# A change to a kernel

A Trainium2 kernel in raw Bass. Each change is traced through the code before it is run; then its result is given, and at the end why.

## The inputs

From the reference program:

~~~python
D_MODEL = 1024
BATCH = 1
SEQ = 1024
DEPTH = 1
N_MIXERS = 2
N_HGRN_LAYERS = (DEPTH + N_MIXERS - 1) // N_MIXERS
N_ATTN_LAYERS = (DEPTH - 1 + N_MIXERS - 1) // N_MIXERS
HGRN_HEAD_DIM = 128
HGRN_HEADS = D_MODEL // HGRN_HEAD_DIM
HGRN_CHUNK = 64
ATTN_HEADS = 16
ATTN_HEAD_DIM = D_MODEL // ATTN_HEADS
DILATED_GROUPS = ((128, 1), (512, 4), (2048, 16))
N_GROUPS = len(DILATED_GROUPS)
ATTN_BLOCK = 128
MLP_HIDDEN = 4 * D_MODEL
NORM_EPS = 1e-6
MIX_WIDTH = D_MODEL
CONV_WIDTH = MIX_WIDTH // 2
CONV_GROUPS = 8
CONV_K = 3
RET_WIDTH = MIX_WIDTH - CONV_WIDTH
RET_HEADS = 4
RET_HEAD_DIM = RET_WIDTH // RET_HEADS
RET_CHUNK = 128
ROPE_BASE = 10000.0
D_FF = 4 * D_MODEL
IN_COLS = 3 * CONV_WIDTH + 4 * RET_WIDTH
_drawn_inputs = setup_inputs
def setup_inputs(seed=0):
    out = dict(first_inputs(seed))
    for name, value in second_inputs(seed + 1).items():
        if name != "x":
            out[name + "_2"] = value
    return out
def setup_inputs(seed=0):
    import zlib
    import numpy as np
    out = dict(_drawn_inputs(seed))
    spreads = {}
    factors = {'hgrn_out_norm': 3.254, 'ret_norm_g_2': 3.215, 'norm_mlp': 2.721, 'conv_norm_g_2': 2.883}
    for name, (base, spread) in spreads.items():
        noise = np.random.default_rng([zlib.crc32(name.encode()), seed]).standard_normal(out[name].shape)
        drawn = base * np.exp(spread * noise) if base else spread * noise
        out[name] = __import__('jax').numpy.asarray(drawn.astype(out[name].dtype))
    for name, factor in factors.items():
        out[name] = (out[name] * factor).astype(out[name].dtype)
    return out
~~~

## The kernel

This version passes the check below. Parts that the changes do not touch are left out, as marked.

~~~python
from contextlib import ExitStack
import numpy as np
import concourse.bass as bass
from concourse import mybir
ALU = mybir.AluOpType
ACT = mybir.ActivationFunctionType
F32 = mybir.dt.float32
F32R = mybir.dt.float32r
U8 = mybir.dt.uint8
P = 128
D = 1024
S = 1024
KT = D // P
HALF = 512
NH = S // HALF
BLK = 128
NB = S // BLK
EPS = 1e-6
FF = 4 * D
WINO = 4
# ... lines 21 to 23 left out
HEADS1 = D // P
HEADS2 = 4
CONV_TILES = 4
# ... lines 27 to 36 left out
X_WINO = 4
# ... lines 38 to 45 left out
U_G2 = U_IN2 + 3 * HEADS2
U_CONV = U_G2 + HEADS2
# ... lines 48 to 54 stand in the diff
T_NORM0 = 0
T_HGRN = T_NORM0 + 2
T_HGRN2 = T_HGRN + len(HG_NEWER)
# ... lines 58 to 60 left out
T_RET = T_NORM2 + 4
# ... lines 62 to 76 stand in the diff
        at -= len(RET_ORDER) - 2
# ... lines 78 to 87 left out
    n, stride, first = step
# ... lines 89 to 91 left out
def earlier_uses(step, back=0):
    if isinstance(step, int):
        return (step + back) // 2
    n, stride, first = step
# ... lines 96 to 98 left out
def build(nc, stream, x_t, gains, conv_w, lower_bound, head_rows, head_scalars, rope, ident_in, ones_in, masks_in, x_park, op_park, out_t):
    with ExitStack() as ctx:
        cursor = [(nc.sbuf_base + 2047) // 2048 * 2048]
        def place(name, shape, dtype=F32, at=None):
            size = int(np.prod(shape[1:])) * (1 if dtype == U8 else 4)
            if at is None:
                at = cursor[0]
                cursor[0] += (size + 31) // 32 * 32
            return nc.alloc_sbuf_tensor_at(name, shape, dtype, offset=at)
# ... lines 108 to 113 left out
        KB = 1024
        at_x, at_r0, at_r1 = room(32 * KB), room(88 * KB), room(64 * KB)
# ... lines 116 to 124 left out
        inv_rms = place("inv_rms", [P, S], at=at_inv)
# ... lines 126 to 129 left out
        conv_u = place("conv_u", [P, S + 2], at=at_sum)
        at_work = at_r0 + 64 * KB
        work = place("work", [P, 4, HALF], at=at_work)
        o_keep = place("o_keep", [P, S], at=at_work)
        o_sq = place("o_sq", [P, S], at=at_work + 4 * KB)
        wide_rms = place("conv_rms", [P, NB, P], at=at_work + 4 * KB)
        sig = place("sig", [P, NH, HALF], at=at_sig)
        sq_sum_g = place("sq_sum_g", [P, NH, HALF], at=at_inv)
        masks_f32 = place("masks_f32", [P, 2, LEVELS - 1, BLK], at=at_r1)
        ident = place("ident", [P, P])
        ones = place("ones", [P, 3])
        gain = place("gain", [P, 9, KT])
        lb = place("lb", [P, 5, KT])
        cw = place("cw", [P, 3, CONV_TILES])
        tok_rms = place("tok_rms", [P, 2, NB, 2])
        G_MIX1, G_MLP1, G_MIX2, G_MLP2, G_FINAL, G_OUT1, G_OUT2, G_END1, G_END1_MIX2 = range(9)
        ho = place("hgrn_o", [P, KT, S], at=at_r1)
# ... lines 147 to 153 stand in the diff
        b = a + 4 * KB
        for n in range(1, LEVELS):
            h_d.append(place(f"hgrn_decay{2 ** n}", [P, S >> n], at=b))
            b += max((S >> n) * 4, 32)
        h_v = place("hgrn_v", [P, NB, P], at=a + 12 * KB)
        h_k_t = place("hgrn_k_t", [P, NB, P], at=a + 16 * KB)
        h_state = place("hgrn_state", [P, NB, P], at=a + 20 * KB)
# ... lines 161 to 178 left out
        for op, m, half in ((B11, 4, 0), (T1, 4, 1), (B21, 6, 0), (B22, 6, 1)):
# ... lines 180 to 195 left out
        r_s = place("ret_scores", [P, NB, BLK], at=a)
        r_k_t = place("ret_k_t", [P, NB, P], at=a + 4 * KB)
        r_v = place("ret_v", [P, NB, P], at=a + 8 * KB)
        r_state = place("ret_state", [P, NB, P], at=a + 12 * KB)
        a = at_r1 + 32 * KB
        r_q = place("ret_q", [P, S], at=a)
        r_k = place("ret_k", [P, S], at=a + 4 * KB)
        r_cos = place("ret_cos", [P, S], at=a + 8 * KB)
# ... lines 204 to 212 stand in the diff
        first_landed = [[sem(f"unit{u}_landed{part}") for part in range(3)] + [w_landed[u]] for u in range(2)]
# ... lines 214 to 223 left out
        evac = sem("evac")
# ... lines 225 to 267 left out
        q_sig, gates, g_sig = sem("q_sig"), sem("gates"), sem("g_sig")
        qk_ready = sem("qk_ready")
        level_mixed = sem("level_mixed")
# ... lines 271 to 302 left out
        early_product = side_ps[:, 0, HALF:S]
# ... lines 304 to 567 left out
        def _(pe):
# ... lines 569 to 608 left out
            def pair_free(step):
                if not (isinstance(step, int) and step < 2):
                    pe.wait_ge(side_taken[step_pair(step)], earlier_uses(step))
                return step_pair(step)
            def taken_from(step):
                pe.wait_ge(side_taken[step_pair(step)], earlier_uses(step, 2))
# ... lines 615 to 618 left out
            def blocks_128(pair, lhs, rhs, n=NB):
                for c in range(n):
# ... lines 621 to 637 stand in the diff
                n = groups.stop - groups.start
                for c in chunks:
                    mm = nc.tensor.matmul(side_ps[:, pair, c * n:(c + 1) * n], squares[:, c * BLK:(c + 1) * BLK],
                                          ones[:, groups], start=True, stop=True)
                if finished:
                    mm.then_inc(side_done, 1)
            def spread(pair, which=0, wide=None, chunks=range(NB)):
                for c in chunks:
                    src = tok_rms[:, which, c, 0:1].to_broadcast([P, P]) if wide is None else wide[:, c]
                    mm = nc.tensor.transpose(side_ps[:, pair, c * BLK:(c + 1) * BLK], src, ident[:])
                mm.then_inc(side_done, 1)
# ... lines 649 to 658 left out
            def stage_start(u, region, count, t_norm, sums_count, roots):
# ... lines 660 to 662 left out
# ... lines 663 to 681 stand in the diff
                                         ap=[[2 * S, P], [S - BLK + size, 2], [2 * size, BLK // (2 * size)],
                                             [1, size]])
                        mm = nc.tensor.matmul(side_ps[:, pair, j * BLK:(j + 1) * BLK], h_mix[:, j], moving,
                                              start=True, stop=True)
                    mm.then_inc(side_done, 1)
                def newer_level(number):
                    if newer:
# ... lines 689 to 721 stand in the diff
                def out_then_fourth_level():
                    out()
                    newer_level(4)
                u = n * 3
# ... lines 726 to 732 stand in the diff
# ... lines 733 to 759 left out
            tiles(0, 0, 0, range(KT - 2, KT), into=early_product).then_inc(prod, 1)
            norm_spread(T_NORM0 + 1, 1)
            hgrn_iteration(0, 0, mid_start=True)
# ... lines 763 to 770 stand in the diff
# ... lines 771 to 844 left out
            def mlp(u0, index, before, h_before, t_norm, count, roots):
# ... lines 846 to 1012 left out
                pe.wait_ge(evac, 2 * u - 4)
# ... lines 1014 to 1017 left out
                pe.wait_ge(evac, 2 * u - 2)
# ... lines 1019 to 1025 left out
            def ret_old(n, name):
# ... lines 1027 to 1041 stand in the diff
                if name == "scores":
                    pe.wait_ge(qk_ready, n + (HEADS1 + 1))
# ... lines 1044 to 1050 stand in the diff
                    if half == 0:
                        pair_free(T_NORM2 + n)
# ... lines 1053 to 1120 left out
        def _(dve):
            def tokens(half):
                return slice(half * HALF, (half + 1) * HALF)
            def bank(slot, half):
                return prod_ps[:, 2 * slot + half]
            def wait_prod(u, half):
                dve.wait_ge(prod, u * 2 + (half + 1))
            def done_step(step):
                dve.wait_ge(side_done, step_number(step) + 1)
                return side_ps[:, step_pair(step)]
            def taken(step):
                return side_taken[step_pair(step)]
# ... lines 1133 to 1141 left out
            def scaled(dst, u, slot, half, product=None):
                wait_prod(u, half)
                nc.vector.tensor_tensor(dst, bank(slot, half) if product is None else product, inv_rms[:, tokens(half)], ALU.mult
                                        ).then_inc(evac, 1)
# ... lines 1146 to 1216 left out
            def normed(roots):
                dve.wait_ge(root_ready, roots)
# ... lines 1219 to 1225 stand in the diff
                project, prev = not gates_now, 1 - par
# ... lines 1227 to 1233 stand in the diff
                    pairs = S // (2 * h)
                    dec = h_d[number - 1][:].rearrange("p (n two) -> p n two", two=2)
                    grown = bass.AP(tensor=h_kq[b], offset=0,
                                    ap=[[2 * S, P], [S + h, 2], [2 * h, pairs], [1, h]])
                    other = bass.AP(tensor=h_d[number - 1], offset=1,
                                    ap=[[2 * pairs, P], [-1, 2], [2, pairs], [0, h]])
                    nc.vector.tensor_tensor(grown, grown, other, ALU.mult).then_inc(level_fed, 1)
# ... lines 1241 to 1247 stand in the diff
                        nc.vector.tensor_tensor(h_s[b][:], scores, ident[:].unsqueeze(1).to_broadcast(
                            [P, NB, BLK]), ALU.mult).then_inc(taken(step), 1)
                    else:
                        h, pairs = 1 << (number - 1), BLK >> number
                        for odd in range(2):
# ... lines 1253 to 1257 left out
                            last = nc.vector.copy_predicated(
                                kept, mask.to_broadcast([P, NB // 2, pairs, h]),
                                new.rearrange("p j (n h) -> p j n h", h=h))
                        last.then_inc(taken(step), 1)
                    dve.drain()
                def newer_level(number):
                    if newer:
                        level(prev, number)
                def group(j):
# ... lines 1267 to 1287 stand in the diff
                            dve.drain()
                def third(j):
                    if gates_now:
                        h = 3 * (n - HEADS1) + j // 2
                        gate_low(h, j % 2, 16 + 2 * h + j % 2 + 1)
                if older:
                    level(par, LEVELS - 1)
                newer_level(0)
                group(0)
                newer_level(1)
                if not gates_now:
                    second(0)
                group(1)
# ... lines 1301 to 1307 stand in the diff
                        dve.drain()
                        last = nc.vector.scalar_tensor_tensor(
                            h_state[:, c + 1], h_state[:, c], h_d[LEVELS - 1][:, c:c + 1], kv[:, c],
                            ALU.mult, ALU.add)
                    last.then_inc(taken(step), 1)
                    dve.drain()
                    dve.sem_inc(states_ready, 1)
                newer_level(2)
# ... lines 1316 to 1325 stand in the diff
                group(2)
# ... lines 1327 to 1339 left out
                if project:
# ... lines 1341 to 1347 stand in the diff
                second(4)
# ... lines 1349 to 1352 left out
            hgrn_iteration(0, 0)
            load_masks()
# ... lines 1355 to 1362 stand in the diff
                gate_take(u0, h, half)
# ... lines 1364 to 1694 left out
            def head_const(table, n, a, b):
                return table[:, n, a:b] if isinstance(n, int) else \
                    table[:, bass.ds(n, 1), a:b].rearrange("p a s -> p (a s)")
            def ret_states(n):
# ... lines 1699 to 1706 left out
                last.then_inc(taken(step), 1)
                dve.drain()
                dve.sem_inc(states_ready, 1)
            def ret_out(n):
                step = ret_step(n, "o")
                nc.vector.tensor_copy(o_keep[:], done_step(step)).then_inc(taken(step), 1)
                dve.drain()
                dve.sem_inc(o_kept, 1)
            def ret_back(n):
                o_at = ro[:, n] if isinstance(n, int) else ro[:, bass.ds(n, 1)].rearrange("p a s -> p (a s)")
                step = ret_step(n, "back")
# ... lines 1718 to 1725 stand in the diff
                    ret_v(n - 1)
                rotated(r_q, u, s0, 0)
# ... lines 1728 to 1741 left out
                if first:
                    nc.vector.tensor_copy(r_rms[:], done_step(T_NORM2 + 3)).then_inc(taken(T_NORM2 + 3), 1)
# ... lines 1744 to 1746 left out
# ... lines 1747 to 1764 stand in the diff
# ... lines 1765 to 1789 left out
            def conv_factor(j):
                t = T_CONV + 2 * j
                nc.vector.tensor_scalar(tok_rms[:, 0].rearrange("p c g -> p (c g)"),
                                        done_step(t)[:, 0:2 * NB], 1.0 / CONV_GROUP, EPS,
                                        ALU.mult, ALU.add).then_inc(taken(t), 1)
                dve.drain()
                nc.vector.reciprocal(tok_rms[:, 0], tok_rms[:, 0]).then_inc(var_ready, 1)
            def conv_widen(j):
                dve.wait_ge(root_ready, HEADS1 + HEADS2 + 4 + j)
# ... lines 1799 to 1801 left out
            def conv_y(j):
                t, tile = T_CONV + 2 * j + 1, HEADS2 + j
                nc.vector.scalar_tensor_tensor(o_keep[:], o_keep[:], gain[:, G_OUT2, tile:tile + 1],
                                               done_step(t), ALU.mult, ALU.mult).then_inc(taken(t), 1)
# ... lines 1806 to 1808 left out
# ... lines 1809 to 1843 stand in the diff
# ... lines 1844 to 1846 left out
            def last_advance(u0):
# ... lines 1848 to 1850 left out
                def take(n):
# ... lines 1852 to 1855 left out
                    nc.vector.tensor_tensor(x_res[:, m, tokens(half)], bank(m % 2, half),
                                            x_res[:, m, tokens(half)], ALU.add).then_inc(evac, 1)
# ... lines 1858 to 1897 left out
        def _(act):
# ... lines 1899 to 1902 left out
            def tokens(half):
                return slice(half * HALF, (half + 1) * HALF)
# ... lines 1905 to 1928 left out
            for half in range(NH):
                act.wait_ge(prod, half + 1)
                nc.scalar.activation(h_v_t[0][:, tokens(half)], prod_ps[:, half], ACT.Copy).then_inc(evac, 1)
            root(1, one_norm)
            act.wait_ge(side_done, T_NORM0 + 2)
            nc.scalar.activation(inv_rms[:, HALF:S], side_ps[:, 1, HALF:S], ACT.Copy).then_inc(half_spread, 1)
            def sigmoid_g(u0, h, half):
                act.wait_ge(evac, 2 * (u0 + h) + half + 1)
                nc.scalar.activation(sig[:, half], g_in[:, half], ACT.Sigmoid).then_inc(g_sig, 1)
            def high_y(h, half, y_before):
                act.wait_ge(y_full, y_before + 2 * h + half + 1)
                nc.scalar.activation(hi[1][:, h, tokens(half)], g_in[:, half], ACT.Copy).then_inc(u_high, 1)
            def squares_o(count):
                act.wait_ge(o_kept, count - HEADS1)
# ... lines 1943 to 1979 stand in the diff
                def newer_gather(number):
                    if newer:
# ... lines 1982 to 2005 stand in the diff
                    root(n, one_norm)
                newer_gather(6)
# ... lines 2008 to 2020 stand in the diff
# ... lines 2021 to 2358 left out
            def last_squares(u0):
                for n, (m, half) in enumerate(LAST_ORDER):
                    act.wait_ge(evac, 2 * u0 + n + 1)
# ... lines 2362 to 2367 left out
    first = ("P1", "P5", "P6", "P2", "P3")
# ... lines 2369 to 2372 left out
def level_masks():
    s, t = np.arange(BLK)[:, None], np.arange(BLK)[None, :]
    out = np.zeros((BLK, 2, LEVELS - 1, BLK), np.float32)
    for n in range(LEVELS - 1):
        h = 1 << n
        mask = (s // (2 * h) == t // (2 * h)) & (s % (2 * h) < h) & (t % (2 * h) >= h)
        out[:, 0, n], out[:, 1, n] = mask, mask.T
    return out
# ... lines 2381 to 2394 stand in the diff
    half = P // 2
# ... lines 2396 to 2402 stand in the diff
    return np.asarray(v).reshape(-1, P).T
def kernel(**inputs):
# ... lines 2405 to 2451 left out
    for g in range(2):
# ... lines 2453 to 2459 stand in the diff
        "head_rows": head_rows,
# ... lines 2461 to 2469 left out
    out_t = nc.dram_tensor("out_t", (KT, P, S), F32, kind="ExternalOutput").ap()
# ... lines 2471 to 2474 stand in the diff
~~~

## The check

Each version is built for the chip and then run in the instruction-level simulator with its race detector on. The run must end, and the outputs must be finite and agree with the reference within bounds. A version can fail by a data race, a semaphore race, a deadlock, NaN or inf, wrong values, a read of memory that it has not written, or a refusal by the build. The simulator fills memory that was never written with NaN and refuses most reads of bytes that still belong to an earlier tile.

## Change 1, to the kernel above

~~~diff
--- before.py
+++ after.py
@@ -48,7 +48,7 @@
 U_OUT2 = U_CONV + 3 * CONV_TILES
 U_MLP2 = U_OUT2 + KT
 UNITS = U_MLP2 + MLP_UNITS[1]
-HG_ORDER = ("v", "L7", "L0", "k", "L1", "kv", "L2", "T", "L3", "o", "L4", "L5", "L6", "back")
+HG_ORDER = ("v", "L7", "L0", "k", "L1", "kv", "L2", "L3", "o", "L4", "L5", "L6", "back")
 HG_NEWER = ("L0", "L1", "L2", "L3", "L4", "L5", "L6")
 HG_OLDER = tuple(x for x in HG_ORDER if x not in HG_NEWER)
 RET_ORDER = ("v", "kv", "o", "scores", "back", "k")
@@ -62,15 +62,18 @@
 T_CONV = T_RET + len(RET_ORDER) * HEADS2
 T_NORM3 = T_CONV + 2 * CONV_TILES
 T_NORM4 = T_NORM3 + 2
-C_DECAY, C_XI = 0, BLK
-C_ZETA, C_CHUNK = 0, 1
-def hgrn_step(n, name):
+C_DECAY, C_XI = 0, 2 * BLK
+C_ZETA, C_CHUNK = 0, 2
+TOKEN_AT = np.arange(S).reshape(NB, BLK)
+TOKEN_AT[1::2] = TOKEN_AT[1::2, ::-1]
+TOKEN_AT = TOKEN_AT.reshape(S)
+def hgrn_step(n, name, i=None, par=0):
     order = HG_ORDER
     if isinstance(n, int):
         order = {1: HG_NEWER, HEADS1 + 1: HG_OLDER}.get(n, HG_ORDER)
         first = T_HGRN if n == 1 else T_HGRN2 + len(HG_ORDER) * (n - 2)
         return first + order.index(name)
-    return n, len(HG_ORDER), T_HGRN2 - 2 * len(HG_ORDER) + order.index(name)
+    return i, 2 * len(HG_ORDER), T_HGRN2 + (par - 2) * len(HG_ORDER) + order.index(name)
 def ret_step(n, name):
     at = RET_ORDER.index(name)
     if name in ("scores", "k"):
@@ -147,7 +150,16 @@
         a = at_r1 + 32 * KB
         h_v_t = [place(f"hgrn_v_t{b}", [P, S], at=a + b * 28 * KB) for b in range(2)]
         h_kq = [place(f"hgrn_kq{b}", [P, 2, S], at=a + 4 * KB + b * 12 * KB) for b in range(2)]
-        h_k, h_q = [t[:, 0] for t in h_kq], [t[:, 1] for t in h_kq]
+        h_side = [[t[:, side] for t in h_kq] for side in range(2)]
+        def h_part(b, query, half=None):
+            first, pairs = (0, NB // 2) if half is None else (half * HALF, NB // 4)
+            even, odd = (S, -S) if query else (0, S)
+            return bass.AP(tensor=h_kq[b], offset=even + first,
+                           ap=[[2 * S, P], [2 * BLK, pairs], [BLK + odd, 2], [1, BLK]])
+        def h_block(b, query, c):
+            return h_kq[b][:, (c + query) % 2, c * BLK:(c + 1) * BLK]
+        def by_chunk(x):
+            return x.rearrange("p (j o t) -> p j o t", o=2, t=BLK)
         h_s = [place(f"hgrn_scores{b}", [P, NB, BLK], at=a + 12 * KB + b * 12 * KB) for b in range(2)]
         a = at_x
         h_d = [place("hgrn_f", [P, S], at=a)]
@@ -204,9 +216,11 @@
         r_sin = place("ret_sin", [P, S], at=a + 12 * KB)
         r_qx = place("ret_q_xi", [P, S], at=a + 16 * KB)
         r_v_t = place("ret_v_t", [P, S], at=a + 20 * KB)
-        r_c = place("ret_rows", [P, HEADS2, 2 * BLK], at=a + 24 * KB)
+        r_c = place("ret_rows", [P, HEADS2, 4 * BLK], at=at_r0 + 72 * KB)
+        conv_c = place("conv_c", [P, S], at=at_r0 + 80 * KB)
+        conv_t = place("conv_taps", [P, S], at=at_r0 + 84 * KB)
         r_rms = place("end1_inv_rms", [P, S], at=a + 28 * KB)
-        r_c1 = place("ret_scalars", [P, HEADS2, 2])
+        r_c1 = place("ret_scalars", [P, HEADS2, 3])
         prod_ps = ctx.enter_context(nc.psum_tensor("prod_ps", [P, 4, HALF], F32))
         side_ps = ctx.enter_context(nc.psum_tensor("side_ps", [P, 2, S], F32))
         w_landed = [sem("w_landed0"), sem("w_landed1")]
@@ -621,17 +635,18 @@
                     mm = nc.tensor.matmul(side_ps[:, pair, c * BLK:(c + 1) * BLK], lhs(c), rhs(c),
                                           start=True, stop=True)
                 mm.then_inc(side_done, 1)
-            def turn(pair, src, chunks=range(NB)):
-                for c in chunks:
-                    mm = nc.tensor.transpose(side_ps[:, pair, c * BLK:(c + 1) * BLK],
-                                             src[:, c * BLK:(c + 1) * BLK], ident[:])
+            def turn(pair, src):
+                for c in range(NB):
+                    mm = nc.tensor.transpose(side_ps[:, pair, c * BLK:(c + 1) * BLK], src(c), ident[:])
                 mm.then_inc(side_done, 1)
+            def block_of(x):
+                return lambda c: x[:, c * BLK:(c + 1) * BLK]
             def outputs(pair, v, scores, state, q):
                 for c in range(NB):
                     dst = side_ps[:, pair, c * BLK:(c + 1) * BLK]
                     mm = nc.tensor.matmul(dst, scores[:, c], v[:, c], start=True, stop=(c == 0))
                     if c > 0:
-                        mm = nc.tensor.matmul(dst, q[:, c * BLK:(c + 1) * BLK], state[:, c],
+                        mm = nc.tensor.matmul(dst, q(c), state[:, c],
                                               start=False, stop=True)
                 mm.then_inc(side_done, 1)
             def sums(pair, squares, groups=slice(0, 1), chunks=range(NB), finished=True):
@@ -663,19 +678,20 @@
                 norm_spread(t_norm + 1, roots)
                 product(u + 1, 1, 0, region)
                 product(u + 1, 1, 1, region)
-            def hgrn_iteration(n, par, mid_start=False):
+            def hgrn_iteration(n, par, mid_start=False, i=None):
                 static = isinstance(n, int)
                 newer, older = not (static and not 1 <= n <= HEADS1), not (static and not 2 <= n <= HEADS1 + 1)
                 prev = 1 - par
+                def step(name):
+                    return hgrn_step(n, name, i, par)
                 def level(number, h, b):
                     if number == 0:
                         pe.wait_ge(qk_ready, h + 1)
-                        pair = pair_free(hgrn_step(n, "L0"))
-                        blocks_128(pair, lambda c: h_k[b][:, c * BLK:(c + 1) * BLK],
-                                   lambda c: h_q[b][:, c * BLK:(c + 1) * BLK])
+                        pair = pair_free(step("L0"))
+                        blocks_128(pair, lambda c: h_block(b, False, c), lambda c: h_block(b, True, c))
                         return
                     pe.wait_ge(level_mixed, h * (LEVELS - 1) + number)
-                    pair = pair_free(hgrn_step(n, f"L{number}"))
+                    pair = pair_free(step(f"L{number}"))
                     size = (1 << number) // 2
                     for j in range(NB // 2):
                         moving = bass.AP(tensor=h_kq[b], offset=(2 * j + 1) * BLK,
@@ -689,33 +705,28 @@
                         level(number, n - 1, prev)
                 def turn_v_and_last_level():
                     if older:
-                        pair = pair_free(hgrn_step(n, "v"))
+                        pair = pair_free(step("v"))
                         pe.wait_ge(evac, n * 6 - 9)
-                        turn(pair, h_v_t[par])
+                        turn(pair, block_of(h_v_t[par]))
                         level(LEVELS - 1, n - 2, par)
                 def turn_k():
                     if older:
                         pe.wait_ge(level_fed, n * LEVELS - LEVELS)
-                        turn(pair_free(hgrn_step(n, "k")), h_k[par])
+                        turn(pair_free(step("k")), lambda c: h_block(par, False, c))
                 def chunk_kv():
                     if older:
-                        taken_from(hgrn_step(n, "v"))
-                        taken_from(hgrn_step(n, "k"))
-                        blocks_128(pair_free(hgrn_step(n, "kv")), lambda c: h_k_t[:, c], lambda c: h_v[:, c], NB - 1)
-                def turn_scores():
-                    if older:
-                        taken_from(hgrn_step(n, "L7"))
-                        turn(pair_free(hgrn_step(n, "T")), h_s[par][:].rearrange("p c t -> p (c t)"),
-                             range(1, NB, 2))
+                        taken_from(step("v"))
+                        taken_from(step("k"))
+                        blocks_128(pair_free(step("kv")), lambda c: h_k_t[:, c], lambda c: h_v[:, c], NB - 1)
                 def out():
                     if older:
                         pe.wait_ge(states_ready, n - 1)
-                        taken_from(hgrn_step(n, "T"))
-                        outputs(pair_free(hgrn_step(n, "o")), h_v, h_s[par], h_state, h_q[par])
+                        taken_from(step("L7"))
+                        outputs(pair_free(step("o")), h_v, h_s[par], h_state, lambda c: h_block(par, True, c))
                 def back():
                     if older:
                         pe.wait_ge(o_normed, n - 1)
-                        turn(pair_free(hgrn_step(n, "back")), o_keep)
+                        turn(pair_free(step("back")), block_of(o_keep))
                 def kv_then_second_level():
                     chunk_kv()
                     newer_level(2)
@@ -726,7 +737,7 @@
                 slots = [(u + j // 2, (par + j // 2) % 2, j % 2) for j in range(6)]
                 mids = [turn_v_and_last_level, turn_k, kv_then_second_level, lambda: newer_level(3), None,
                         lambda: newer_level(6)]
-                ends = [lambda: newer_level(0), lambda: newer_level(1), turn_scores, out_then_fourth_level,
+                ends = [lambda: newer_level(0), lambda: newer_level(1), None, out_then_fourth_level,
                         lambda: newer_level(5), back]
                 for j, (uu, slot, half) in enumerate(slots):
                     if mid_start and j < 5:
@@ -763,8 +774,8 @@
             for n in range(1, 4):
                 hgrn_iteration(n, n % 2)
             with pe.Fori(2, HEADS1 // 2) as i:
-                hgrn_iteration(i * 2, 0)
-                hgrn_iteration(i * 2 + 1, 1)
+                hgrn_iteration(i * 2, 0, i=i)
+                hgrn_iteration(i * 2 + 1, 1, i=i)
             hgrn_iteration(HEADS1, 0)
             hgrn_iteration(HEADS1 + 1, 1)
             units(U_G1, HEADS1 // 2, 0, 3)
@@ -1027,15 +1038,15 @@
                 pair = all_taken(ret_step(n, name))
                 if name == "v":
                     pe.wait_ge(v_t_ready, n + 1)
-                    turn(pair, r_v_t)
+                    turn(pair, block_of(r_v_t))
                 elif name == "kv":
                     blocks_128(pair, lambda c: r_k_t[:, c], lambda c: r_v[:, c], NB - 1)
                 elif name == "o":
                     pe.wait_ge(states_ready, n + (HEADS1 + 1))
-                    outputs(pair, r_v, r_s, r_state, r_qx)
+                    outputs(pair, r_v, r_s, r_state, block_of(r_qx))
                 else:
                     pe.wait_ge(o_normed, n + (HEADS1 + 1))
-                    turn(pair, o_keep)
+                    turn(pair, block_of(o_keep))
             def ret_new(n, name):
                 first_k = isinstance(n, int) and n == 0 and name == "k"
                 pair = (pair_free if first_k else all_taken)(ret_step(n, name))
@@ -1044,7 +1055,7 @@
                     blocks_128(pair, lambda c: r_k[:, c * BLK:(c + 1) * BLK],
                                lambda c: r_q[:, c * BLK:(c + 1) * BLK])
                 else:
-                    turn(pair, r_k)
+                    turn(pair, block_of(r_k))
             def both_sums(half):
                 pe.wait_ge(norm_sum, 3 + half)
                 for n, total in enumerate((flat_sum, flat_sum_g)):
@@ -1219,7 +1230,7 @@
                 o = o_keep[:].rearrange("p (c v) -> p c v", c=NB)
                 nc.vector.tensor_tensor(o, o, tok_rms[:, 0, :, 0:1].to_broadcast([P, NB, P]), ALU.mult
                                         ).then_inc(o_normed, 1)
-            def hgrn_iteration(n, par):
+            def hgrn_iteration(n, par, i=None):
                 static = isinstance(n, int)
                 gates_now = static and n >= HEADS1
                 newer, older = not (static and not 1 <= n <= HEADS1), not (static and not 2 <= n <= HEADS1 + 1)
@@ -1227,7 +1238,7 @@
                 u = n * 3
                 def grow(b, number):
                     if number == 0:
-                        nc.vector.tensor_tensor(h_q[b], h_q[b], h_d[0][:], ALU.mult
+                        nc.vector.tensor_tensor(h_part(b, True), h_part(b, True), by_chunk(h_d[0][:]), ALU.mult
                                                 ).then_inc(level_fed, 1)
                         return
                     h = 1 << (number - 1)
@@ -1241,7 +1252,7 @@
                     nc.vector.tensor_tensor(h_d[number][:], dec[:, :, 0], dec[:, :, 1], ALU.mult)
                     dve.drain()
                 def level(b, number):
-                    step = hgrn_step(n, f"L{number}")
+                    step = hgrn_step(n, f"L{number}", i, par)
                     scores = done_step(step).rearrange("p (c t) -> p c t", c=NB)
                     grow(b, number)
                     if number == 0:
@@ -1267,21 +1278,27 @@
                     if gates_now:
                         gate_take(U_G1, 3 * (n - HEADS1) + j // 2, j % 2)
                         return
-                    dst = (h_v_t[par], h_k[par], h_q[par])[j // 2]
-                    if static and n == 0 and j < 2:
-                        dve.wait_ge(evac, j + 1)
-                        nc.vector.tensor_tensor(dst[:, tokens(j)], dst[:, tokens(j)], inv_rms[:, tokens(j)], ALU.mult)
+                    if j < 2:
+                        dst = h_v_t[par][:, tokens(j)]
+                        if static and n == 0:
+                            dve.wait_ge(evac, j + 1)
+                            nc.vector.tensor_tensor(dst, dst, inv_rms[:, tokens(j)], ALU.mult)
+                        else:
+                            scaled(dst, u, par, j)
                         return
-                    scaled(dst[:, tokens(j % 2)], u + j // 2, (par + j // 2) % 2, j % 2,
-                           early_product if static and n == 0 and j == 4 else None)
+                    half, slot = j % 2, (par + j // 2) % 2
+                    wait_prod(u + j // 2, half)
+                    src = early_product if static and n == 0 and j == 4 else bank(slot, half)
+                    nc.vector.tensor_tensor(h_part(par, j >= 4, half), by_chunk(src),
+                                            by_chunk(inv_rms[:, tokens(half)]), ALU.mult).then_inc(evac, 1)
                 def second(j):
                     if gates_now:
                         h = 3 * (n - HEADS1) + j // 2
                         gate_mul(ho, G_OUT1, h, j % 2, 2 * h + j % 2 + 1)
                     elif j >= 4:
                         dve.wait_ge(q_sig, n * 2 + (j - 3))
-                        q = h_q[par][:, tokens(j - 4)]
-                        last = nc.vector.scalar_tensor_tensor(q, q, float(P) ** -0.5, sig[:, j - 4],
+                        q = h_part(par, True, j - 4)
+                        last = nc.vector.scalar_tensor_tensor(q, q, float(P) ** -0.5, by_chunk(sig[:, j - 4]),
                                                               ALU.mult, ALU.mult)
                         if j == 5:
                             last.then_inc(qk_ready, 1)
@@ -1301,7 +1318,7 @@
                 if not gates_now:
                     third(0)
                 if older:
-                    step = hgrn_step(n, "kv")
+                    step = hgrn_step(n, "kv", i, par)
                     kv = done_step(step).rearrange("p (c v) -> p c v", c=NB)
                     nc.vector.tensor_copy(h_state[:, 1], kv[:, 0])
                     for c in range(1, NB - 1):
@@ -1316,10 +1333,6 @@
                 if gates_now:
                     second(0)
                     third(0)
-                if older:
-                    step = hgrn_step(n, "T")
-                    turned = done_step(step).rearrange("p (c t) -> p c t", c=NB)
-                    nc.vector.tensor_copy(h_s[par][:, 1::2], turned[:, 1::2]).then_inc(taken(step), 1)
                 if gates_now:
                     newer_level(3)
                 second(1)
@@ -1341,7 +1354,7 @@
                     dve.wait_ge(gates, n * 2 + 2)
                     at = slice(n, n + 1) if static else bass.ds(n, 1)
                     nc.vector.tensor_scalar(h_d[0][:], h_d[0][:], lb[:, 4, at], lb[:, 3, at], ALU.mult, ALU.add)
-                    nc.vector.tensor_scalar(h_k[par], h_k[par], lb[:, 4, at], None, ALU.mult)
+                    nc.vector.tensor_scalar(h_part(par, False), h_part(par, False), lb[:, 4, at], None, ALU.mult)
                 if older:
                     normed(n)
                 newer_level(6)
@@ -1355,8 +1368,8 @@
             for n in range(1, 4):
                 hgrn_iteration(n, n % 2)
             with dve.Fori(2, HEADS1 // 2) as i:
-                hgrn_iteration(i * 2, 0)
-                hgrn_iteration(i * 2 + 1, 1)
+                hgrn_iteration(i * 2, 0, i=i)
+                hgrn_iteration(i * 2 + 1, 1, i=i)
             hgrn_iteration(HEADS1, 0)
             hgrn_iteration(HEADS1 + 1, 1)
             def gate(u0, o, gain_row, h, half, g_before, high_before):
@@ -1718,8 +1731,8 @@
                 nc.vector.tensor_copy(o_at, done_step(step)).then_inc(taken(step), 1)
             def make_qx(n):
                 nc.vector.tensor_tensor(
-                    r_qx[:].rearrange("p (c t) -> p c t", c=NB), r_q[:].rearrange("p (c t) -> p c t", c=NB),
-                    head_const(r_c, n, C_XI, C_XI + BLK).unsqueeze(1).to_broadcast([P, NB, BLK]), ALU.mult)
+                    r_qx[:].rearrange("p (j t) -> p j t", j=NB // 2), r_q[:].rearrange("p (j t) -> p j t", j=NB // 2),
+                    head_const(r_c, n, C_XI, C_XI + 2 * BLK).unsqueeze(1).to_broadcast([P, NB // 2, 2 * BLK]), ALU.mult)
             def ret_iteration(n, par, first=False):
                 u, s0, s1 = n * 3 + U_IN2, par, 1 - par
                 if not first:
@@ -1747,18 +1760,21 @@
                 scaled(r_v_t[:, tokens(0)], u + 2, s0, 0)
                 step = ret_step(n, "scores")
                 nc.vector.tensor_tensor(
-                    r_s[:], done_step(step).rearrange("p (c t) -> p c t", c=NB),
-                    head_const(r_c, n, C_DECAY, C_DECAY + BLK).unsqueeze(1).to_broadcast([P, NB, BLK]), ALU.mult
-                ).then_inc(taken(step), 1)
+                    r_s[:].rearrange("p (j o) t -> p j (o t)", o=2),
+                    done_step(step).rearrange("p (j t) -> p j t", j=NB // 2),
+                    head_const(r_c, n, C_DECAY, C_DECAY + 2 * BLK).unsqueeze(1).to_broadcast([P, NB // 2, 2 * BLK]),
+                    ALU.mult).then_inc(taken(step), 1)
                 if not first:
                     ret_back(n - 1)
                 scaled(r_v_t[:, tokens(1)], u + 2, s0, 1)
                 dve.drain()
                 dve.sem_inc(v_t_ready, 1)
                 step = ret_step(n, "k")
-                nc.vector.tensor_scalar(r_k_t[:].rearrange("p c k -> p (c k)"), done_step(step),
-                                        head_const(r_c1, n, C_ZETA, C_ZETA + 1), None, ALU.mult
-                                        ).then_inc(taken(step), 1)
+                turned = done_step(step).rearrange("p (c k) -> p c k", c=NB)
+                for odd in range(2):
+                    last = nc.vector.tensor_scalar(r_k_t[:, odd::2], turned[:, odd::2],
+                                                   head_const(r_c1, n, C_ZETA + odd, C_ZETA + odd + 1), None, ALU.mult)
+                last.then_inc(taken(step), 1)
             ret_iteration(0, 0, True)
             ret_iteration(1, 1)
             with dve.Fori(1, HEADS2 // 2) as i:
@@ -1809,35 +1825,43 @@
                 nc.vector.tensor_tensor(lo[1][:, tile], o_keep[:], hi[1][:, tile].bitcast(F32), ALU.subtract
                                         ).then_inc(u_ready, 2)
                 dve.drain()
+            def in_order(tensor, row, before, half, odd):
+                first = before + half * HALF + (2 * BLK - 1 if odd else 0)
+                return bass.AP(tensor=tensor, offset=first,
+                               ap=[[row, P], [2 * BLK, NB // 4], [-1 if odd else 1, BLK]])
             dve.drain()
             nc.vector.memset(conv_u[:, 0:2], 0.0)
             for j in range(CONV_TILES):
                 u = U_CONV + 3 * j
-                scaled(conv_u[:, 2:2 + HALF], u, u % 2, 0)
+                scaled(conv_c[:, tokens(0)], u, u % 2, 0)
                 if j:
                     conv_factor(j - 1)
-                scaled(conv_u[:, 2 + HALF:], u, u % 2, 1)
+                scaled(conv_c[:, tokens(1)], u, u % 2, 1)
                 end_of_block1(2 * j, 2 * j + 1)
                 if j:
                     conv_widen(j - 1)
                 for half in range(NH):
                     scaled(sig[:, half], u + 1, (u + 1) % 2, half)
                     dve.drain()
-                    part = conv_u[:, 2 + half * HALF:2 + (half + 1) * HALF]
-                    nc.vector.tensor_tensor(part, part, sig[:, half], ALU.mult)
+                    for odd in range(2):
+                        nc.vector.tensor_tensor(in_order(conv_u, S + 2, 2, half, odd),
+                                                by_chunk(conv_c[:, tokens(half)])[:, :, odd],
+                                                by_chunk(sig[:, half])[:, :, odd], ALU.mult)
                     if j and half == 0:
                         conv_y(j - 1)
                 dve.drain()
-                nc.vector.tensor_scalar(o_keep[:], conv_u[:, 0:S], cw[:, 0, j:j + 1], None, ALU.mult)
+                nc.vector.tensor_scalar(conv_t[:], conv_u[:, 0:S], cw[:, 0, j:j + 1], None, ALU.mult)
                 for tap in (1, 2):
                     dve.drain()
-                    nc.vector.scalar_tensor_tensor(o_keep[:], conv_u[:, tap:tap + S], cw[:, tap, j:j + 1],
-                                                   o_keep[:], ALU.mult, ALU.add)
+                    nc.vector.scalar_tensor_tensor(conv_t[:], conv_u[:, tap:tap + S], cw[:, tap, j:j + 1],
+                                                   conv_t[:], ALU.mult, ALU.add)
                 for half in range(NH):
                     scaled(sig[:, half], u + 2, u % 2, half)
                     dve.drain()
-                    nc.vector.tensor_tensor(o_keep[:, tokens(half)], o_keep[:, tokens(half)], sig[:, half],
-                                            ALU.mult)
+                    for odd in range(2):
+                        nc.vector.tensor_tensor(by_chunk(o_keep[:, tokens(half)])[:, :, odd],
+                                                in_order(conv_t, S, 0, half, odd),
+                                                by_chunk(sig[:, half])[:, :, odd], ALU.mult)
                 dve.drain()
                 dve.sem_inc(o_kept, 1)
             conv_factor(CONV_TILES - 1)
@@ -1943,37 +1967,37 @@
                 nc.scalar.activation(o_sq[:], o_keep[:], ACT.Square).then_inc(o_squared, 1)
             def gather(b, head, number):
                 h = 1 << (number - 1)
-                q, k = (x.rearrange("p (j odd n two h) -> p j odd n two h", j=NB // 2, odd=2, two=2, h=h)
-                        for x in (h_q[b], h_k[b]))
+                first, second = (x[b].rearrange("p (j odd n two h) -> p j odd n two h", j=NB // 2, odd=2, two=2, h=h)
+                                 for x in h_side)
                 mix = h_mix[:].rearrange("p j (n two h) -> p j n two h", two=2, h=h)
                 act.wait_ge(level_fed, head * LEVELS + number)
-                nc.scalar.activation(mix[:, :, :, 0], k[:, :, 0, :, 0], ACT.Copy)
-                nc.scalar.activation(mix[:, :, :, 1], q[:, :, 1, :, 1], ACT.Copy).then_inc(level_mixed, 1)
+                nc.scalar.activation(mix[:, :, :, 0], first[:, :, 0, :, 0], ACT.Copy)
+                nc.scalar.activation(mix[:, :, :, 1], second[:, :, 1, :, 1], ACT.Copy).then_inc(level_mixed, 1)
             def done_step(step):
                 act.wait_ge(side_done, step_number(step) + 1)
                 return side_ps[:, step_pair(step)]
             def taken(step):
                 return side_taken[step_pair(step)]
-            def take_v(n):
-                step = hgrn_step(n, "v")
+            def take_v(n, i=None, par=0):
+                step = hgrn_step(n, "v", i, par)
                 nc.scalar.activation(h_v[:].rearrange("p c v -> p (c v)"), done_step(step), ACT.Copy
                                      ).then_inc(taken(step), 1)
-            def take_k(n):
-                step = hgrn_step(n, "k")
+            def take_k(n, i=None, par=0):
+                step = hgrn_step(n, "k", i, par)
                 nc.scalar.activation(h_k_t[:].rearrange("p c k -> p (c k)"), done_step(step), ACT.Copy
                                      ).then_inc(taken(step), 1)
-            def take_o(n):
-                step = hgrn_step(n, "o")
+            def take_o(n, i=None, par=0):
+                step = hgrn_step(n, "o", i, par)
                 o = done_step(step)
                 nc.scalar.activation(o_sq[:], o, ACT.Square).then_inc(o_squared, 1)
                 nc.scalar.activation(o_keep[:], o, ACT.Copy).then_inc(taken(step), 1)
-            def take_back(n):
-                step = hgrn_step(n, "back")
+            def take_back(n, i=None, par=0):
+                step = hgrn_step(n, "back", i, par)
                 o_at = ho[:, n - 2] if isinstance(n, int) else ho[:, bass.ds(n - 2, 1)].rearrange("p a s -> p (a s)")
                 nc.scalar.activation(o_at, done_step(step), ACT.Copy).then_inc(taken(step), 1)
                 act.drain()
                 act.sem_inc(heads_back, 1)
-            def hgrn_iteration(n, par):
+            def hgrn_iteration(n, par, i=None):
                 static = isinstance(n, int)
                 newer, older = not (static and not 1 <= n <= HEADS1), not (static and not 2 <= n <= HEADS1 + 1)
                 g = n * 6
@@ -1982,24 +2006,24 @@
                         gather(1 - par, n - 1, number)
                 def q_sigmoid(half):
                     act.wait_ge(evac, g + (half + 5))
-                    nc.scalar.activation(sig[:, half], h_q[par][:, tokens(half)], ACT.Sigmoid
+                    nc.scalar.activation(by_chunk(sig[:, half]), h_part(par, True, half), ACT.Sigmoid
                                          ).then_inc(q_sig, 1)
                 def f_sigmoids(half):
                     act.wait_ge(evac, g + (half + 3))
-                    nc.scalar.activation(h_d[0][:, tokens(half)], h_k[par][:, tokens(half)], ACT.Sigmoid)
-                    nc.scalar.activation(h_k[par][:, tokens(half)], h_k[par][:, tokens(half)], ACT.Sigmoid,
-                                         scale=-1.0).then_inc(gates, 1)
+                    f = h_part(par, False, half)
+                    nc.scalar.activation(by_chunk(h_d[0][:, tokens(half)]), f, ACT.Sigmoid)
+                    nc.scalar.activation(f, f, ACT.Sigmoid, scale=-1.0).then_inc(gates, 1)
                 if older:
-                    take_v(n)
+                    take_v(n, i, par)
                 newer_gather(1)
                 if older:
-                    take_k(n)
+                    take_k(n, i, par)
                 newer_gather(2)
                 newer_gather(3)
                 f_sigmoids(0)
                 newer_gather(4)
                 if older:
-                    take_o(n)
+                    take_o(n, i, par)
                 newer_gather(5)
                 f_sigmoids(1)
                 if older:
@@ -2008,13 +2032,13 @@
                 q_sigmoid(0)
                 newer_gather(LEVELS - 1)
                 if older:
-                    take_back(n)
+                    take_back(n, i, par)
                 q_sigmoid(1)
             for n in range(4):
                 hgrn_iteration(n, n % 2)
             with act.Fori(2, HEADS1 // 2) as i:
-                hgrn_iteration(i * 2, 0)
-                hgrn_iteration(i * 2 + 1, 1)
+                hgrn_iteration(i * 2, 0, i=i)
+                hgrn_iteration(i * 2 + 1, 1, i=i)
             def gate_sigmoid(j):
                 sigmoid_g(U_G1, j // 2, j % 2)
             def gate_high(j):
@@ -2381,14 +2405,18 @@
 def retention_constants():
     scale = np.float32(P ** -0.5)
     idx = np.arange(BLK, dtype=np.float32)
-    rows = np.zeros((P, HEADS2, 2 * BLK), np.float32)
-    scalars = np.zeros((P, HEADS2, 2), np.float32)
+    rows = np.zeros((P, HEADS2, 4 * BLK), np.float32)
+    scalars = np.zeros((P, HEADS2, 3), np.float32)
     for h in range(HEADS2):
         log_gamma = np.log(np.float32(1.0) - np.float32(2.0) ** np.float32(-5.0 - h))
         diff = idx[None, :] - idx[:, None]
-        rows[:, h, C_DECAY:C_DECAY + BLK] = np.where(diff >= 0, np.exp(log_gamma * np.maximum(diff, 0)), 0) * scale
-        rows[:, h, C_XI:C_XI + BLK] = np.exp(log_gamma * (idx + 1))[None]
-        scalars[:, h, C_ZETA] = np.exp(log_gamma * (BLK - 1 - idx)) * scale
+        decay = np.where(diff >= 0, np.exp(log_gamma * np.maximum(diff, 0)), 0) * scale
+        xi, zeta = np.exp(log_gamma * (idx + 1)), np.exp(log_gamma * (BLK - 1 - idx)) * scale
+        for odd in range(2):
+            at = idx[::-1].astype(int) if odd else idx.astype(int)
+            rows[:, h, C_DECAY + odd * BLK:C_DECAY + (odd + 1) * BLK] = decay[at][:, at]
+            rows[:, h, C_XI + odd * BLK:C_XI + (odd + 1) * BLK] = xi[at][None]
+            scalars[:, h, C_ZETA + odd] = zeta[at]
         scalars[:, h, C_CHUNK] = np.exp(log_gamma * BLK)
     return rows, scalars
 def rotary_tables():
@@ -2396,7 +2424,7 @@
     freq = (np.float32(1.0) / (np.float32(10000.0) ** (np.arange(half, dtype=np.float32) / np.float32(half))))
     ang = freq.astype(np.float32)[:, None] * np.arange(S, dtype=np.float32)[None]
     cos, sin = np.cos(ang).astype(np.float32), np.sin(ang).astype(np.float32)
-    return np.stack([np.concatenate([cos, cos]), np.concatenate([sin, -sin])])
+    return np.stack([np.concatenate([cos, cos]), np.concatenate([sin, -sin])])[:, :, TOKEN_AT]
 def unit(w, row, col):
     return w[row:row + D, col:col + P].reshape(KT, P, P).transpose(1, 0, 2)
 def by_tile(v):
@@ -2453,7 +2481,7 @@
         ones[g * CONV_GROUP:(g + 1) * CONV_GROUP, 1 + g] = 1.0
     arrays = {
         "stream": stream,
-        "x_t": np.ascontiguousarray(a["x"][0].T).reshape(KT, P, S),
+        "x_t": np.ascontiguousarray(a["x"][0][TOKEN_AT].T).reshape(KT, P, S),
         "gains": np.ascontiguousarray(gains),
         "conv_w": np.ascontiguousarray(a["conv_w_2"].reshape(3, CONV_TILES, P).transpose(2, 0, 1)),
         "lower_bound": np.ascontiguousarray(by_tile(a["hgrn_lower_bound"][0])),
@@ -2471,4 +2499,7 @@
     parks = [nc.dram_tensor(name, (len(SWAPPED), P, 2, S), F32).ap() for name in ("x_park", "op_park")]
     build(nc, *args, *parks, out_t)
     got = run_bass_kernel_spmd(nc, [arrays], core_ids=[0]).results[0]["out_t"]
-    return np.ascontiguousarray(np.asarray(got).reshape(D, S).T).reshape(1, S, D)
+    by_place = np.ascontiguousarray(np.asarray(got).reshape(D, S).T)
+    out = np.empty_like(by_place)
+    out[TOKEN_AT] = by_place
+    return out.reshape(1, S, D)
~~~

### Trace

1. The diff in order.
   - HG_ORDER loses "T" (14 to 13 steps), and `hgrn_step` gains `i, par`.
   - The ret constants double per parity, and TOKEN_AT reverses odd 128-token blocks.
   - h_k and h_q become `h_part`/`h_block` over h_kq.
   - r_c moves to r0+72 KB at 8 KB. conv_c and conv_t are new at r0+80 and r0+84. r_c1 has 3 columns.
   - PE: `turn` takes a function, `turn_scores` is gone, and `out` waits on L7.
   - DVE: grow, group, second and lb scaling use the new views, and the T copy is gone. make_qx, scores, k and conv are rewritten.
   - ACT: gather and the sigmoids use the new views.
   - Host: rotary, x_t and the output are permuted.

2. Step numbers. HG_NEWER has 7 names and HG_OLDER now has 6 (v, L7, k, kv, o, back). T_HGRN=2, T_HGRN2=9. Head n starts at 9+13(n-2): n=2 at 9, n=3 at 22, n=4 at 35, n=9 at 100. In the loop, i=2, par=0 gives 2*26+9-26=35, and par=1 gives 48. Both equal the static formula. At i=3, par=1 the value is 74, equal to 9+13*5. The stride 26 is even, so a pair taken from `first` alone stays right, and this is why `i` rather than n is passed. The region's length falls from 14*7+7=105 to 13*7+6=97. Both are odd, so later pairs keep their parity, given that the hidden lines form the base from the lists.

3. PE issue order against HG_ORDER. Mids and ends give: v, L7; L0; k; L1; kv, L2; (None); L3; o, L4; L5; L6; back. That is the new list. For n=9 only the older ones run: v, L7, k, kv, o, back. This matches HG_OLDER. `ends[2]` is now None where all six were callables before. The code that calls the ends is left out, and nothing printed decides it; mids already held a None.

4. Can the new adjacency deadlock? A step waits for the step two before it. L3 now waits for kv to be taken, and DVE takes kv before `newer_level(2)`. o waits for L2, taken by DVE before level 3. L4 waits for L3, L5 for o (ACT), back for L5, the next v for L6, and the next L7 for back. All of these come earlier on their engines than what they release. With T gone, the waits for L3 and o look further back than before. No cycle appears.

5. Is h_s ready for `out`? `taken_from(step("L7"))` waits for the side_taken count that includes L7. The increment sits on the last copy_predicated of `level(par, LEVELS - 1)`. Can another increment meet the wait? The next step on that pair cannot be issued until L7 is taken, so the count is ordered. `states_ready` still covers h_state. The removed T also made DVE wait for PE. What used that? DVE `group(2)` overwrites keys of head n-2, and DVE has already waited for kv, which PE issues after turn_k. `group(4)` overwrites queries, and its product follows `out` in PE order; the Trainium skill states that MATMULs complete in program order. Closed.

6. The views. `h_part(b, True)` has offset 1024, steps 256 over pairs, -896 over 2, and 1 over 128. Block 0 is at 1024 (side 1) and block 1 at 128 (side 0). The key starts at 0 with step 1152: block 0 on side 0, block 1 at 1152 (side 1). The minimum is 0 and the maximum 2047, so it is in bounds. `h_block` uses side (c+query)%2: query of c=0 is side 1, of c=1 side 0. These agree. Half 1 begins at +512 with two pairs, matching `by_chunk` of 512 columns as 2x2x128. Three free dims equal what `grown` uses. Together query and key writes fill all 2048 columns before any grow reads them.

7. Does grow stay right? `grown` is side 0 first halves and side 1 second halves, times the other half's decay. In an odd, reversed block, side 0 holds queries and the first half is later in time, so the query takes the earlier half's decay. Side 1 second halves hold earlier keys and take the later half's decay. Level 0 multiplies every query by f through the matching chunk view. Chunk decay products ignore order.

8. Level matmuls at block pair j. Mix takes side 0 even-block first halves (keys) and side 1 odd-block second halves (keys). Moving takes side 0 block 2j+1 first halves (queries) and side 1 block 2j second halves (queries). So both kinds come out as [key, query]. For odd blocks the valid entries have row in the second half and column in the first half: exactly `mask.T`, the positions used before. The odd blocks therefore need no turn. L0 keeps the diagonal. v, k_t and o all stand in the same place order.

9. Is there a race on h_kq between DVE key writes and PE query reads? Their elements are disjoint by step 6, as k and q were. ACT gather reads are ordered by level_fed, and the next grow waits for side_done of the level whose matmul needed the gather. h_mix is rewritten only after that level's matmul has ended.

10. Evac counts: n=0, j<2 adds nothing on DVE as before (ACT adds those), and the other groups add one each. f_sigmoids waits at g+3+half and reads the half just written. q_sigmoid likewise at g+5+half.

11. Retention. The odd decay is `decay[at][:, at]`, and xi and zeta are reversed too. The 256-column constant repeats over 4 block pairs. `ret_k_t` uses column 0 or 1, and C_CHUNK=2 fits the three columns. The increment is on the second tensor_scalar, after both PSUM reads on a FIFO engine. The rotary table is indexed by TOKEN_AT.

12. Conv. `in_order` for odd starts at 255 and runs down to 128, then 511 to 384. For conv_u, before=2 and row=1026. Writes cover 2..1025, and the memset covers 0..1. A drain stands between the conv_c/sig writes and their use, and one before the taps. conv_t is fully written before it is read. The output returns to place order in o_keep. `conv_y(j-1)` reads o_keep in half 0, before the new o_keep write.

13. Space: work is r0+64..72 KB, r_c 72..80, conv_c 80..84, conv_t 84..88, within room(88 KB). Persistent growth is one column for 4 heads. Who else lives at r0+72..88 while r_c is loaded or used? Those placements and the DMA's wait are left out. No printed line puts another live tile there, but the load's wait was written for r1+56 KB. This remains the main open risk.

14. Host: x is indexed by TOKEN_AT, and `out[TOKEN_AT] = by_place` inverts it. The permutation stays within blocks, so states between chunks are in order.

15. The forecast is a pass. The riskiest accesses are the odd-block scores without their turn, closed by the side swap of `h_part` with `mask.T`, and `out` after L7, closed by `taken_from(step("L7"))`. The residual risk is r_c's new region against unseen tenants (a race or wrong data), and the None in ends.

Verdict before the run: it passes the check (chance of passing: 77 in 100).

### Result

The version was refused by the build.

~~~text
AssertionError: scalar_tensor_tensor: in0 lowers to [[2048, 128], [256, 2], [-896, 2], [1, 128]], which has 3 free dimensions of more than one element; the compiler back end takes at most two besides the partition dimension (contiguous dimensions merge: slice or rearrange the operand so that they do, or issue one scalar_tensor_tensor per outer index) (the compiler back end: "ScalarTensorTensor instruction requires 2D or 3D inputs")
  line 1131, in build: @block.vector
  line 1366, in _: hgrn_iteration(0, 0)
  line 1361, in hgrn_iteration: second(4)
  line 1301, in second: last = nc.vector.scalar_tensor_tensor(q, q, float(P) ** -0.5, by_chunk(sig[:, j - 4]),
~~~

## Trying a fix

The message refuses a `scalar_tensor_tensor` whose `in0` keeps three free dimensions, [256, 2], [-896, 2] and [1, 128]; at most two may remain. That operand is `h_part(par, True, j - 4)` in `second(4)`. The change replaced a contiguous 512-column slice of `h_q`. Even-block queries lie on side 1 and odd-block queries on side 0, so the parity step is BLK - S = -896 and nothing merges. Step 6 compared the view with `grown`, but that operand belongs to `tensor_tensor`, whose limit differs. A repair needs one instruction per parity, with two free dimensions and `qk_ready` raised only by the last. Splitting here keeps the layout that replaces the turned scores. Other printed `h_part` uses are `tensor_tensor`, `tensor_scalar` or `activation`; the remaining printed `scalar_tensor_tensor` operands have at most two free dimensions.

~~~diff
--- before.py
+++ after.py
@@ -1298,7 +1298,9 @@
                     elif j >= 4:
                         dve.wait_ge(q_sig, n * 2 + (j - 3))
-                        q = h_part(par, True, j - 4)
-                        last = nc.vector.scalar_tensor_tensor(q, q, float(P) ** -0.5, by_chunk(sig[:, j - 4]),
-                                                              ALU.mult, ALU.mult)
+                        for odd in range(2):
+                            q = by_chunk(h_side[1 - odd][par][:, tokens(j - 4)])[:, :, odd]
+                            last = nc.vector.scalar_tensor_tensor(q, q, float(P) ** -0.5,
+                                                                  by_chunk(sig[:, j - 4])[:, :, odd],
+                                                                  ALU.mult, ALU.mult)
                         if j == 5:
                             last.then_inc(qk_ready, 1)
~~~

A pass is expected. Each operand now has [256, 2] and [1, 128] as its free dimensions. The two instructions cover disjoint blocks, and the later one on the in-order engine raises `qk_ready` once, as before. The refused line lies after the PE block in the build, so the None in `ends` was likely accepted. What remains is hidden behind the refusal: the ACT views, the reversed conv reads, and above all the tenants of r0 + 72 KB when `r_c` is loaded. Chance of passing: 72 in 100.

The patched version failed with a data race.

~~~text
RaceCondition: Single-core race (core 0)
WRITE(operand1_lo_54) without proper synchronization with prior op READ(hgrn_kq1_79) which is PE instruction #2046, but this WRITE is only synchronized with PE instructions through #2043.
Prior Instruction I-3942 :  PE Matmult out=[dt.float32@side_ps_set+128:[[2048, 128], [1, 128]]] in=[dt.float32@hgrn_state_92_set+128:[[1024, 128], [1, 128]], dt.float32@hgrn_kq1_79_set+128:[[2048, 128], [1, 128]]] start_tensor_calc=False stop_tensor_calc=True tile_size=(128, 128) tile_position=(0, 0) 
Current Instruction I-10690 : DVE TensorTensor wait:S[u_high]>=25 out=[dt.float32r@operand1_lo_54_set+4096:[[8192, 128], [1, 512]]] in=[dt.float32@g_in_60_set:[[1024, 128], [1, 512]], dt.float32@operand1_hi_52_set+4096:[[8192, 128], [1, 512]]] op=AluOpType.subtract  update:S[u_ready]++1
~~~

### A second try, on top of the first

The first fault is gone; another that it hid now shows. `u_high` 25 is 16 + 2h + j % 2 + 1 with h = 4 and j = 2, so the write is `third(2)` of n = 9. Tile 4 of `operand1_lo` meets side 0 of `hgrn_kq1`. The read of element 128 for output column 128 is block c = 1 in `outputs`. Before the change side 0 held only keys, already turned before `kv`; queries lay on side 1, under tile 5. The side swap puts odd queries under tile 4, while DVE is ordered after PE only to #2043. Step 5 checked `group(4)`, not this writer. The n = 8 counterpart is tile 1 over `hgrn_kq0`, where `newer_level(4)` likely covers it. A repair must wait for step "o" before both sides are overwritten; `third` serves both iterations.

~~~diff
--- before.py
+++ after.py
@@ -1309,4 +1309,6 @@
                     if gates_now:
                         h = 3 * (n - HEADS1) + j // 2
+                        if j >= 2:
+                            done_step(hgrn_step(n, "o", i, par))
                         gate_low(h, j % 2, 16 + 2 * h + j % 2 + 1)
                 if older:
~~~

A pass is expected, with less margin. The wait on `side_done` for step "o" orders every query read before the gate writes over `hgrn_kq0` and `hgrn_kq1`. It should not deadlock: `out` needs `states_ready`, L7 and its pair, all supplied before `third(2)` on DVE, or by ACT. Here a wait for a passed count of `side_done` is harmless. The chief risk is still `r_c` at r0 + 72 KB, whose load was ordered for other bytes, then the conv and retention rewrites. Chance of passing: 66 in 100.

The patched version passed the check.

The run confirms both repairs together, though not on a chip, and shows no fault at `r_c`. The two-way split cures the refusal; the "o" wait cures the race. "A repair needs one instruction per parity" is too strong: one instruction per pair of blocks would also meet the limit, and `tensor_tensor` takes the unsplit view, with the scale applied elsewhere. The n = 8 cover by `newer_level(4)` and the forecast's wait order guess at left-out lines. The placement of `operand1_lo` is left out too: the message shows that the first half of tile 4 meets block 1 on side 0 of `hgrn_kq1`, while tile 5 under side 1 and tile 1 over `hgrn_kq0` are inferred.

## Why change 1 failed

One rule decides the refusal, and a second the race that it hid. The message limits `scalar_tensor_tensor` to two dims besides the partition, after merging; the old contiguous query slice met that. And bytes that another engine reads may be overwritten only when the write is ordered after its last read of them. Before the change, the keys under tile 4 were read for the last time before DVE's wait for `kv` was met. A query's last reader is `out`, which that wait does not cover; the wait for step "o" does.

On a chip. The build refuses this version, so no program exists and nothing reaches a chip.

The trace in hindsight. Step 6 counts rightly when it says "Three free dims equal what `grown` uses." Its fault is to take legality from that for every user of the view, because `grown` feeds `tensor_tensor` only. Listing each user of `h_part` by instruction would have singled out the line in `second` as the `scalar_tensor_tensor` on that view. Step 1 names `second` among the users of the new views, but no later step checks its instruction.

Step 5 asked what else used the removed T wait and answered with `group(2)` and `group(4)` alone. It left out the gate work of n = 9, which writes other tiles over the same bytes, so its "Closed." is false. The question was also too narrow: PE issued T before `out`, so the old wait for T would not have covered the query reads either. It is the move of the odd queries to side 0 that exposes them. Step 9 compared only accesses made through `h_kq` and `h_mix` and missed the gate writes too.

Step 13 put the main risk in the new place of `r_c`; the passing run reported no fault there. Step 4's list of waits also omits L6, which waits for L4. That changes nothing.

To carry over. When a change of layout turns a contiguous operand into a stepped view, count the free dims left after merging and check them for each instruction that takes the view. A `tensor_tensor` accepting the pattern does not show that `scalar_tensor_tensor` does. When a change moves data to other bytes, list every later tile on those bytes and check that its writes are ordered after the new last reader.
